# A change to a kernel

A Trainium2 kernel in Tile. Each change is traced through the code before it is run; then its result is given, and at the end why.

## The inputs

From the reference program:

~~~python
D_MODEL = 1024
BATCH = 1
SEQ = 128
DEPTH = 1
DEC_BATCH = 1
DEC_SEQ = 1024
PAST_LEN = 128
GRID_W = 64
D_RNN = 1024
N_LRU_HEADS = 4
LRU_HEAD_DIM = D_RNN // N_LRU_HEADS
LRU_C = 8.0
CONV_W = 4
CONV_LEFT = 2
CONV_RIGHT = 1
D_FNET = 512
N_FNET_GROUPS = 8
FNET_GROUP_DIM = D_FNET // N_FNET_GROUPS
N_IN = 2 * D_RNN + D_FNET + 2 * D_MODEL
D_FF = ((8 * D_MODEL + 3 * 256 - 1) // (3 * 256)) * 256
EPS = 1e-6
kernel_name = "hybrid_rglru_fnet_diffusion_step"
_drawn_inputs = setup_inputs
def setup_inputs(seed: int = 0) -> dict:
    key = jax.random.key(seed)
    ks = jax.random.split(key, 26)
    f32 = jnp.float32
    nrm = lambda k, s, sc: jax.random.normal(k, s, f32) * sc
    u = jax.random.uniform(ks[15], (DEPTH, 2, D_RNN), f32, minval=0.9, maxval=0.999)
    a0 = u ** (1.0 / LRU_C)
    lru_lambda = jnp.log(a0) - jnp.log1p(-a0)
    return {
        "x_prompt": nrm(ks[0], (BATCH, SEQ, D_MODEL), 1.0),
        "x_sample": nrm(ks[1], (DEC_BATCH, DEC_SEQ, D_MODEL), 1.0),
        "state_lru": nrm(ks[2], (DEC_BATCH, DEPTH, 2, D_RNN), 0.5),
        "c": nrm(ks[3], (DEC_BATCH, D_MODEL), 1.0),
        "c_ctx": nrm(ks[4], (D_MODEL,), 1.0),
        "norm1_g": 1.0 + nrm(ks[5], (DEPTH, D_MODEL), 0.02),
        "norm2_g": 1.0 + nrm(ks[6], (DEPTH, D_MODEL), 0.02),
        "ada_w": nrm(ks[7], (DEPTH, D_MODEL, 6 * D_MODEL), 0.02),
        "ada_b": nrm(ks[8], (DEPTH, 6 * D_MODEL), 0.02),
        "w_in": nrm(ks[9], (DEPTH, D_MODEL, N_IN), D_MODEL ** -0.5),
        "b_in": nrm(ks[10], (DEPTH, N_IN), 0.02),
        "conv_w": nrm(ks[11], (DEPTH, CONV_W, D_RNN), CONV_W ** -0.5),
        "conv_b": nrm(ks[12], (DEPTH, D_RNN), 0.02),
        "lru_wa": nrm(ks[13], (DEPTH, 2, N_LRU_HEADS, LRU_HEAD_DIM, LRU_HEAD_DIM), LRU_HEAD_DIM ** -0.5),
        "lru_ba": nrm(ks[14], (DEPTH, 2, D_RNN), 0.02),
        "lru_wx": nrm(ks[16], (DEPTH, 2, N_LRU_HEADS, LRU_HEAD_DIM, LRU_HEAD_DIM), LRU_HEAD_DIM ** -0.5),
        "lru_bx": nrm(ks[17], (DEPTH, 2, D_RNN), 0.02),
        "lru_lambda": lru_lambda,
        "w_lru_out": nrm(ks[18], (DEPTH, D_RNN, D_MODEL), D_RNN ** -0.5),
        "w_fnet_out": nrm(ks[19], (DEPTH, D_FNET, D_MODEL), D_FNET ** -0.5),
        "w_out": nrm(ks[20], (DEPTH, D_MODEL, D_MODEL), D_MODEL ** -0.5),
        "ffn_w_in": nrm(ks[21], (DEPTH, D_MODEL, 2 * D_FF), D_MODEL ** -0.5),
        "ffn_w_out": nrm(ks[22], (DEPTH, D_FF, D_MODEL), D_FF ** -0.5),
        "final_g": 1.0 + nrm(ks[23], (D_MODEL,), 0.02),
    }
def setup_inputs(seed=0):
    import zlib
    import numpy as np
    out = dict(_drawn_inputs(seed))
    spreads = {}
    factors = {'norm1_g': 4.608, 'norm2_g': 7.801, 'lru_ba': 8.0, 'lru_bx': 7.469, 'final_g': 2.907}
    for name, (base, spread) in spreads.items():
        noise = np.random.default_rng([zlib.crc32(name.encode()), seed]).standard_normal(out[name].shape)
        drawn = base * np.exp(spread * noise) if base else spread * noise
        out[name] = __import__('jax').numpy.asarray(drawn.astype(out[name].dtype))
    for name, factor in factors.items():
        out[name] = (out[name] * factor).astype(out[name].dtype)
    return out
~~~

## The kernel

This version passes the check below. Parts that the changes do not touch are left out, as marked.

~~~python
import math
import sys
from contextlib import ExitStack
import numpy as np
import concourse.bass as bass
import concourse.tile as tile
from concourse import mybir
from concourse._compat import with_exitstack
F32 = mybir.dt.float32
F32R = mybir.dt.float32r
AF = mybir.ActivationFunctionType
ALU = mybir.AluOpType
PSUM = bass.MemoryType.PSUM
DRAM = bass.MemoryType.DRAM
P = 128
D = 1024
KD = D // P
LAT = 1024
CTX = 128
T = LAT + CTX
CH = T // 3
H = T // 2
HC = H // 2
NPRE = 6
# ... lines 25 to 34 left out
_VECS = [("n1g", 8), ("n2g", 8), ("fg", 8), ("b_in", 36), ("cw", 32), ("cb", 8), ("ba", 16), ("bx", 16),
         ("lam", 16), ("st", 16), ("ada_b", 48), ("c", 16)]
# ... lines 37 to 42 left out
class Step:
    def __init__(self, t, pe, post=None, pieces=(), pre=None, before=None, quiet=False):
        self.t, self.pe, self.post, self.pieces, self.pre, self.before = t, pe, post, list(pieces), pre, before
        self.quiet, self.after = quiet, None
        self.cap = 3 - max(1, len(self.pieces))
@with_exitstack
def kernel_body(ctx: ExitStack, tc: tile.TileContext, xT, vecs, cbc, bfb, ada1, ada2, w_in, w_xf, gatew,
                         w_lru, w_fnet, w_fnq, w_out, w_uv, w_ff, w_ff2, dftc, dftx, identd, y_out, st_out):
    nc = tc.nc
    nc_v, nc_a, nc_p, nc_t, nc_s = nc.vector, nc.scalar, nc.gpsimd, nc.tensor, nc.sync
    cst = ctx.enter_context(tc.tile_pool(name="cst", bufs=1))
    lp = ctx.enter_context(tc.tile_pool(name="lp", bufs=4))
    tp = ctx.enter_context(tc.tile_pool(name="tp", bufs=NT))
    sm = ctx.enter_context(tc.tile_pool(name="sm", bufs=2))
    psa = ctx.enter_context(tc.tile_pool(name="psa", bufs=2, space=PSUM))
    dr = ctx.enter_context(tc.tile_pool(name="dr", bufs=1, space=DRAM))
    pools, open_pools = {}, {}
    def open_pool(key, *defs, **kw):
        for g in reversed(open_pools.pop(key, [])):
            g.__exit__(None, None, None)
        gs = [tc.tile_pool(name=n, bufs=b, reuse_waits="tile", **kw) for n, b in defs]
        for (n, _), g in zip(defs, gs):
            pools[n.rstrip("0123456789")] = g.__enter__()
        open_pools[key] = gs
    def close_pools():
        for key in list(open_pools):
            open_pool(key)
    scope = {"w": 0}
    def scope_w(n):
        scope["w"] = n
        open_pool("w", *([("wraw%d" % n, 4), ("who%d" % n, 5)] if n == 1 else [("wraw%d" % n, 3), ("whl%d" % n, 3)]))
    ctx.enter_context(tc.manual_schedule())
    scope_w(0)
    open_pool("z", ("psz0", 2), space=PSUM)
    held = []
    def live():
        held[:] = [t for t in held if sys.getrefcount(t) > 3]
        return len(held)
    def TT(name, dt=F32, shape=(P, T)):
        t = tp.tile(list(shape), dt, name=name, tag="T")
        held.append(t)
        return t
    def LL(name, shape=(P, T)):
        return lp.tile(list(shape), F32, name=name, tag="L")
    def Z(name="z"):
        return pools["psz"].tile([P, 3, 512], F32, name=name, tag="z")
    def G(name="g"):
        return pools["psg"].tile([P, 2, 512], F32, name=name, tag="g")
    def A(name="a"):
        return psa.tile([P, 512], F32, name=name, tag="a")
    gelu_d = dr.tile([KD, P, T], F32, name="gelu_d")
# ... lines 94 to 100 stand in the diff
    nc_s.dma_start(vec[:], vecs)
    ident = cst.tile([P, P], F32, name="ident")
    nc_s.dma_start(ident[:], identd)
    adaw = {}
    def ada_load(q):
        adaw[q] = []
        for k in range(0, KD, 2):
            t = TT(f"ada{q}_{k}", shape=(P, 2, 512))
            nc_s.dma_start(t[:], ada1[q, k // 2])
            adaw[q].append(t)
    x = []
    def x_load(*ks):
        for k in ks:
            t = TT(f"x{k}")
            nc_s.dma_start(t[:], xT[k])
            x.append(t)
    ada_load(0)
    def V(name, i=0, n=1):
        return vec[:, VOFF[name] + i:VOFF[name] + i + n]
    ones = cst.tile([P, P], F32, name="ones")
    nc_v.memset(ones, 1.0)
    omean = cst.tile([P, 2], F32, name="omean")
    nc_v.memset(omean, 1.0 / D)
    epst = cst.tile([P, 1], F32, name="epst")
    nc_v.memset(epst, EPS)
    stt = cst.tile([P, 16], F32, name="stt")
    s1 = cst.tile([P, 2, 8], F32, name="s1")
    b1 = cst.tile([P, 2, 8], F32, name="b1")
# ... lines 129 to 142 left out
    state = {"dma": 0, "prep": 0}
    raws, hls = {}, {}
    class Item:
        def __init__(self, dma, prep, scope):
            self.dma, self.prep, self.scope = dma, prep, scope
# ... lines 148 to 158 left out
    def piece_prep(i):
        if isinstance(pieces[i], Item):
            hls[i] = pieces[i].prep()
            return
        r = raws.pop(i)
        h = pools["whl"].tile([P, 2, 1024], F32R, name="hl", tag="hl")
        nc_a.copy(h[:, 0], r)
# ... lines 166 to 169 left out
    def advance(dma_to, prep_to):
        end = next((i for i in range(state["prep"], len(pieces)) if scopes[i] != scope["w"]), len(pieces))
        prep_to = min(prep_to, end)
        dma_to = min(dma_to, end)
        while state["prep"] < prep_to:
            if state["dma"] <= state["prep"]:
                piece_dma(state["dma"])
                state["dma"] += 1
            piece_prep(state["prep"])
            state["prep"] += 1
        while state["dma"] < dma_to:
            piece_dma(state["dma"])
            state["dma"] += 1
    woven = []
    def weave():
        for f in woven.pop(0) if woven else ():
            f()
    def mm3(ps, hl, wk, ks, xhi, xlo, first, last):
        for k in ks:
            weave()
# ... lines 190 to 192 left out
            for i, (w, xx) in enumerate(passes):
# ... lines 194 to 196 left out
    def split(src, hi, lo, eng=None):
        (eng or nc_v.tensor_copy)(hi, src)
        nc_v.tensor_sub(lo, src, hi.bitcast(F32))
# ... lines 200 to 205 left out
    def stat_mean(acc, *spans):
        st = A("st")
        for t, (a, _, _, _) in enumerate(q for s in spans for q in token_tiles(*s)):
            nc_t.matmul(st[:, 2 * t:2 * t + 2], acc[:, a:a + P], omean[:], start=True, stop=True)
        return st
    def stat_rsqrt(st, n):
        r = sm.tile([P, 18], F32, name="r", tag="r")
        nc_a.activation(r[:, :2 * n], st[:, :2 * n], AF.Sqrt, bias=epst[:])
# ... lines 214 to 218 left out
    def stat_bcast(rr, dst, skip=None):
        for t, o in enumerate(dst):
# ... lines 221 to 226 left out
    def softplus():
        sp = LL("sp", (P, 144))
# ... lines 229 to 232 left out
        nc_v.tensor_tensor(na, nl, lam, op=ALU.min)
# ... lines 234 to 236 left out
        nc_v.tensor_scalar(e2, ey, 2.0, None, op0=ALU.add)
# ... lines 238 to 250 left out
        nc_v.tensor_scalar(pm, nl, 0.0, None, op0=ALU.max)
        nc_v.scalar_tensor_tensor(spp, ser, 2.0, pm, op0=ALU.mult, op1=ALU.add)
        nc_v.tensor_scalar(spn, spp, -8.0, None, op0=ALU.mult)
        nc_v.tensor_scalar(spp, spp, 8.0, None, op0=ALU.mult)
    hhi, hlo = [None] * KD, [None] * KD
    def ada_split(q):
        hl = []
        for j in range(4):
# ... lines 259 to 261 left out
            nc_a.copy(hi, raw)
# ... lines 263 to 273 left out
    def to_row(ps, n):
        row = LL("row", (P, 512))
        nc_a.copy(row[:4, :n], ps[:4, :n])
# ... lines 277 to 296 left out
    def make_xs(k):
        xshi[k] = TT(f"xshi{k}", F32R)
        xslo[k] = TT(f"xslo{k}", F32R)
        for v, sl in enumerate((slice(0, LAT), slice(LAT, T))):
            nc_a.mul(xshi[k][:, sl], x[k][:, sl], s1[:, v, k:k + 1])
        for v, sl in enumerate((slice(0, LAT), slice(LAT, T))):
            nc_v.scalar_tensor_tensor(xslo[k][:, sl], x[k][:, sl], s1[:, v, k:k + 1], xshi[k][:, sl].bitcast(F32),
                                      op0=ALU.mult, op1=ALU.subtract)
    def make_h(k):
        nc_a.activation(x[k][:, :LAT], x[k][:, :LAT], AF.Identity, bias=b1[:, 0, k:k + 1], scale=s1[:, 0, k:k + 1])
        nc_a.activation(x[k][:, LAT:], x[k][:, LAT:], AF.Identity, bias=b1[:, 1, k:k + 1], scale=s1[:, 1, k:k + 1])
        hhi[k] = TT(f"hhi{k}", F32R)
        hlo[k] = TT(f"hlo{k}", F32R)
        split(x[k], hhi[k], hlo[k], nc_a.copy)
    bg = []
    def drain(n=0):
        while len(bg) > n:
            bg.pop(0)[0]()
    def zpost_sigmoid_spill(dst, bi):
        def post(ps, m):
            s = TT("sg")
            nc_a.activation(v3(s[:]), ps[:, :, :CH], AF.Sigmoid, bias=V("b_in", bi + m))
            nc_p.dma_start(dst[m], s[:])
            cost["A"] += 1.3
        return post
    def zstep(piece, post, m, hi=None, lo=None, free=False):
        box = {}
        def pe(hl):
# ... lines 325 to 327 left out
            if free:
                (hi or hhi).clear()
                (lo or hlo).clear()
        return Step(11.75, pe, lambda: post(box["ps"], m), [piece])
    def yr_post(ps, m):
        s = TT("gel")
        nc_a.activation(v3(s[:]), ps[:, :, :CH], AF.Gelu_apprx_tanh, bias=V("b_in", 8 + m))
        nc_p.dma_start(gelu_d[m], s[:])
# ... lines 336 to 346 left out
    def ada_tasks():
        def load(n):
            t = LL("adar", (P, 1024))
# ... lines 350 to 362 left out
        def fin():
# ... lines 364 to 369 left out
            env.clear()
        return [(start, 4.8, 0)] + [((lambda n=n: dot(n)), 0, 2.6) for n in range(32)] + [(fin, 0, 1.0)]
    xc, xchi, xclo = {}, {}, {}
    def xr_post(ps, b):
        xp = LL("xp", (P, 1158))
        for o in (0, 1026, 1156):
            nc_p.memset(xp[:, o:o + 2], 0.0)
# ... lines 377 to 380 left out
        ac = LL("ac", (P, 1158))
        cw = [V("cw", 8 * k + b) for k in range(4)]
        nc_a.activation(ac[:, :1154], xp[:, :1154], AF.Identity, bias=V("cb", b), scale=cw[0])
# ... lines 384 to 392 left out
        split(t, xchi[b], xclo[b])
        cost["A"] += 3.2
        cost["D"] += 6.3
    def gate_steps(b):
        box = {}
        steps = []
        hd = b // 2
        for g in range(4):
# ... lines 401 to 407 left out
            def post(g=g):
                t = TT(f"g{b}_{g}")
# ... lines 410 to 414 left out
                if g == 3:
                    bg.extend(lru_tasks(b, box))
# ... lines 417 to 419 left out
            steps.append(Step(2.95, pe, post, [gatew[b // 2, b % 2]] if g == 0 else [], quiet=g < 3))
        return steps
    def lru_tasks(b, box):
# ... lines 423 to 426 left out
        def f_load():
            e["gel"] = LL("gelr")
            nc_s.dma_start(e["gel"][:], gelu_d[b])
        def f_exp(d):
            a[d] = TT(f"a{b}{d}")
            nc_a.activation(a[d], r[d], AF.Exp, scale=spn[:, 8 * d + b:8 * d + b + 1])
        def f_tanh(d):
            nc_a.activation(r[d], r[d], AF.Tanh, scale=spp[:, 8 * d + b:8 * d + b + 1])
        def f_ix(d):
            nc_v.tensor_mul(gi[d], gi[d], xc[b])
        def f_sq(d):
            sq[d] = TT(f"sq{b}{d}")
            (nc_p, nc_v)[d].tensor_mul(sq[d], a[d], a[d])
# ... lines 440 to 443 left out
        def f_scan(d):
            nc_v.tensor_mul(r[d], r[d], gi[d])
            h0 = V("st", 8 * d + b)
            if d == 0:
                nc_v.tensor_tensor_scan(sq[d][:, :LAT], a[d][:, :LAT], r[d][:, :LAT], h0, op0=ALU.mult, op1=ALU.add)
                nc_v.tensor_tensor_scan(sq[d][:, LAT:], a[d][:, LAT:], r[d][:, LAT:], 0.0, op0=ALU.mult, op1=ALU.add)
                nc_v.tensor_copy(stt[:, b:b + 1], sq[d][:, T - 1:T])
            else:
# ... lines 452 to 455 left out
                nc_v.tensor_tensor_scan(rv(sq[d], LAT, T), rv(a[d], LAT, T), rv(r[d], LAT, T), 0.0,
# ... lines 457 to 460 left out
        def f_p():
            nc_v.tensor_mul(sq[0], sq[0], e["gel"])
            nc_p.dma_start(p_d[b], sq[0][:])
            del xc[b]
            for q in (a, sq, r, gi):
                q.clear()
            box.clear()
            e.clear()
        seq = [(f_load, 0, 0)]
        for f, ca, cd in ((f_exp, 1.35, 0), (f_tanh, 1.35, 0), (f_ix, 0, 1.35), (f_sq, 0, 0.7), (f_m2, 0, 1.35),
                          (f_sqrt, 1.3, 0), (f_scan, 0, 3.1)):
            for d in range(2):
                seq.append(((lambda f=f, d=d: f(d)), ca, cd))
        seq.append((f_rec, 0, 1.35))
        seq.append((f_p, 0, 1.35))
        return seq
# ... lines 477 to 480 left out
    def xf_before():
        drain()
# ... lines 483 to 489 left out
    def xf_step(hf):
        box = {}
        def pe(hl):
            zs = [Z(), Z()]
            box["zs"] = zs
            for t in range(9):
                weave()
# ... lines 497 to 517 left out
        def post():
            out((6, 8))
            box.clear()
        return Step(23.5, pe, post, [w_xf[hf, 0], w_xf[hf, 1]], before=xf_before if hf == 0 else None)
    def dft_a(ct):
        c0 = (ct % 2) * P
        def part(q):
# ... lines 525 to 534 left out
            for c in range(2):
                o = uv[:, c, 4 * q:4 * q + 4, :].rearrange("p (e r) w -> p e r w", e=2)
                (nc_v.tensor_copy if c else nc_a.copy)(o, pv[:, c])
# ... lines 538 to 548 left out
    def dft_b(ct):
        def part(q):
# ... lines 551 to 565 left out
            nc_a.copy(dst[:m, :, 0:2, o * 64:o * 64 + 64], pv[:m, :n, :, 0:64])
# ... lines 567 to 574 left out
    def dft_c(pair, odd):
        def grid_part():
            f = F[pair, odd] = LL("F", (P, 2, NF))
# ... lines 578 to 586 left out
            for h in range(2):
                (nc_v.tensor_copy if h else nc_a.copy)(
# ... lines 589 to 592 left out
        def rest_part():
            f = F.pop((pair, odd))
# ... lines 595 to 601 left out
            if odd:
                seq = [(dx[:, 136 + 62 * (1 - t):264 + 62 * (1 - t)], uc[:, 2 * pair + t, C2:]) for t in range(2)]
                seq += [(dx[:, 326 + 2 * (1 - t):454 + 2 * (1 - t)], uc[:, 2 * pair + t, :C2]) for t in range(2)]
            else:
                seq = [(dc[:, 388 + 64 * (1 - t):516 + 64 * (1 - t)], uc[:, 2 * pair + t, :C2]) for t in range(2)]
            for i, (w, xx) in enumerate(seq):
                nc_t.matmul(o, w, xx, start=(i == 0), stop=(i == len(seq) - 1))
# ... lines 609 to 618 left out
            split(f, fhi[i], flo[i], nc_a.copy)
            if odd:
                for q in range(2):
                    del fx["va", pair, q]
                if pair == 1:
                    fx.clear()
                    x_, r = nyq["x"], nyq.pop("f")
                    nc_a.copy(x_[:72], r[:72])
# ... lines 627 to 630 left out
    def nyq_before():
        nyq["x"] = TT("nqx", F32R, (P, 2, NF))
        nyq["f"] = TT("nqf", F32, (P, 2, NF))
        nc_p.memset(nyq["f"][:72], 0.0)
        r = nyq["r"] = LL("nqr", (P, 1024))
        nc_p.memset(r[:72], 0.0)
        for o in (0, 32, 64):
            nc_s.dma_start(r[o:o + 8], w_fnq)
    def nyq_weights():
        r = nyq.pop("r")
        w = nyq["w"] = TT("nqw", F32R, (P, 1024))
        nc_a.copy(w[:72], r[:72])
# ... lines 643 to 645 left out
    lbox = {}
    def load_l(key, src, new=None):
        t = (new or LL)("ld")
        nc_s.dma_start(t[:], src)
        lbox[key] = t
    ob_op = {}
    def ob_item(m):
# ... lines 653 to 656 left out
        def prep():
            if m % 2 == 0:
                ob_op[m // 2] = pools["whl"].tile([P, 2, 1024], F32R, name="hl", tag="hl")
            h, r = ob_op[m // 2], box.pop("r")
            s = LL("fe", (P, 512))
# ... lines 662 to 664 left out
            nc_a.copy(h[:, 0, o], s)
# ... lines 666 to 669 left out
        return Item(dma, prep, 0)
    def ob_steps(m):
        box = {}
        def part(odd, hl):
            w = ob_op[m // 2]
            ps = box["ps"]
            for k in range(2):
                for i, (we, x_) in enumerate(((0, fhi), (0, flo), (1, fhi))):
# ... lines 678 to 688 left out
        def post_e():
            box["e"] = TT("eb", shape=(P, 2, NF))
            nc_a.copy(box["e"], box["ps"][:, :2, :NF])
            cost["A"] += 0.8
        def pe_o(hl):
            part(1, hl)
            if m % 2 == 1:
                del ob_op[m // 2]
            if m == KD - 1:
                fhi.clear()
                flo.clear()
                nyq.clear()
        def post_o():
            g = TT("gbob")
            sb = lbox.pop(("sgb", m))
            ps, eb = box["ps"], box["e"]
            n = LAT + C2
            rows = ps[:, :2, :8 * NW].rearrange("p h (r w) -> p h r w", w=NW)
            er = eb[:, :, :8 * NW].rearrange("p h (r w) -> p h r w", w=NW)
            nc_a.copy(g[:, :LAT].rearrange("p (h r w) -> p h r w", h=2, w=64)[:, :, :, 0:NW], rows)
            nc_a.copy(g[:, LAT:n].rearrange("p (h n) -> p h n", h=2), ps[:, :2, 8 * NW:NF])
            g3 = g[:, :LAT].rearrange("p (r w) -> p r w", w=64)
            for h, r0, r1, to in ((0, 1, 8, slice(15, 8, -1)), (1, 0, 8, slice(8, 0, -1)), (0, 0, 1, slice(0, 1))):
                nc_v.scalar_tensor_tensor(g3[:, to, 63:32:-1], er[:, h, r0:r1, 1:32], 2.0, rows[:, h, r0:r1, 1:32],
                                          op0=ALU.mult, op1=ALU.subtract)
            gx = g[:, LAT:]
            for h, a, b in ((0, 1, NC), (1, NC, CTX - C2 + 1)):
                o = 8 * NW - h * NC
# ... lines 717 to 723 stand in the diff
        return (Step(1.95, pe_e, post_e, [ob_item(m), ob_item(m + 1)] if m % 2 == 0 else []),
                Step(1.65, pe_o, post_o))
    def sgb_load(*ms):
        for m in ms:
            load_l(("sgb", m), sgb_d[m], TT)
    phi, plo = [None] * KD, [None] * KD
    def p_tasks():
        def f(k):
            t = TT("pl")
            nc_s.dma_start(t[:], p_d[k])
            lbox["p", k] = t
        def g(k):
            if k + 2 < KD:
                f(k + 2)
            phi[k] = TT(f"phi{k}", F32R)
            plo[k] = TT(f"plo{k}", F32R)
            split(lbox.pop(("p", k)), phi[k], plo[k], nc_a.copy)
        return [((lambda: (f(0), f(1))), 0, 0)] + [((lambda k=k: g(k)), 1.2, 1.4) for k in range(KD)]
    mx = [[None] * KD, [None] * KD]
    def oa_post(ps, m):
        s = lbox.pop(("sga", m))
        q = lbox.pop(("gbob", m))
        nc_v.tensor_mul(v3(s[:]), ps[:, :, :CH], v3(s[:]))
        nc_v.tensor_add(s, s, q)
        for h in range(2):
            sc = s[:, h * H:(h + 1) * H]
            t = mx[h][m] = TT("mx", F32R, (P, 2, H))
            nc_a.copy(t[:, 0], sc)
            nc_v.tensor_sub(t[:, 1], sc, t[:, 0].bitcast(F32))
        cost["D"] += 4.2
        cost["A"] += 1.4
    x2 = [None] * KD
    acc2 = {}
    def resid(dst, ps, gq, m, src, lo, hi):
        e = min(hi, LAT)
        nc_v.scalar_tensor_tensor(dst[:, lo:e], ps[:, :e - lo], mods[:, gq, 0, m:m + 1], src[:, lo:e],
                                  op0=ALU.mult, op1=ALU.add)
        if e < hi:
            nc_v.scalar_tensor_tensor(dst[:, e:hi], ps[:, e - lo:hi - lo], mods[:, gq, 1, m:m + 1], src[:, e:hi],
                                      op0=ALU.mult, op1=ALU.add)
    def resid2(dst, ps, gq, m, src):
        nc_v.scalar_tensor_tensor(dst[:, :768].rearrange("p (c n) -> p c n", c=2), ps[:, 0:2, :CH],
                                  mods[:, gq, 0, m:m + 1], src[:, :768].rearrange("p (c n) -> p c n", c=2),
                                  op0=ALU.mult, op1=ALU.add)
    def accum_sq(m, lo, hi, add, new=None):
        if lo not in acc2:
            if "a" not in acc2:
                acc2["a"] = LL("acc2")
            acc2[lo] = True
            nc_a.activation(acc2["a"][:, lo:hi], x2[m][:, lo:hi], AF.Square)
        else:
            s = (new or LL)("sq2", shape=(P, hi - lo))
            nc_a.activation(s, x2[m][:, lo:hi], AF.Square)
# ... lines 777 to 782 stand in the diff
                    nc_t.matmul(ps[:, c, :HC], w(e, k), xx[:, c * HC:(c + 1) * HC],
                                start=(first and i == 0 and j == 0), stop=(last and i == len(ks) - 1 and j == 2), skip_group_check=not first)
    def two(ap):
        return ap.rearrange("p (c n) -> p c n", c=2)
    def wo_step(m, half):
        box = {}
        lo = half * H
        def pe(hl):
            if half == 0:
                w = hl[0]
                if m >= 5:
                    lbox["wo", m] = w
            else:
                w = lbox.pop(("wo", m)) if m >= 5 else hl[0]
            ps = box["ps"] = G()
            mm_half(ps, lambda e, k: w[:, e, k * P:(k + 1) * P], range(KD), lambda k: (mx[half][k][:, 0], mx[half][k][:, 1]))
            if m == (4 if half else KD - 1):
# ... lines 800 to 805 stand in the diff
            if half == 0:
                x2[m] = TT(f"x2_{m}")
                nc_v.scalar_tensor_tensor(two(x2[m][:, :H]), ps[:, :, :HC], mods[:, 0, 0, m:m + 1], two(src[:, :H]),
                                          op0=ALU.mult, op1=ALU.add)
            else:
                e = LAT - H - HC
                for v, c, a, n in ((0, 0, 0, HC), (0, 1, 0, e), (1, 1, e, HC - e)):
                    o = c * HC + a
                    nc_v.scalar_tensor_tensor(x2[m][:, H + o:H + o + n], ps[:, c, a:a + n], mods[:, 0, v, m:m + 1],
                                              src[:, o:o + n], op0=ALU.mult, op1=ALU.add)
            nc_p.dma_start(x2_d[m][:, lo:lo + H], x2[m][:, lo:lo + H])
            accum_sq(m, lo, lo + H, nc_v.tensor_add)
            cost["D"] += 1.7
            cost["A"] += 0.8
        def pre():
            t = LL("ld", (P, H))
            nc_s.dma_start(t[:], xT[m][:, lo:lo + H])
            lbox["x", m, half] = t
        return Step(6.4, pe, post, [] if half and m >= 5 else [w_out[m]], pre=pre)
    bop, b22, thi, tlo = [None] * KD, [None] * 4, [None] * KD, [None] * KD
    nb = {}
    spans2 = (((0, H),), ((H, LAT), (LAT, T)))
    def norm2_sum(half):
        st = stat_mean(acc2["a"], *spans2[half])
        nb["rr"] = stat_rsqrt(st, 5)
    def norm2_bcast(half):
        if half == 0:
            z = G("bc")
            flat = z[:].rearrange("p c n -> p (c n)")
            nb["bc"] = [flat]
        else:
            nb["bc"] = [A("bc")[:], A("bc")[:]]
        dst, skip = [], []
        for s, o in zip(spans2[half], nb["bc"]):
            for _, c, a, n in token_tiles(*s):
                dst.append(o[:, a - s[0]:a - s[0] + n])
                skip.append(c)
        stat_bcast(nb["rr"], dst, skip)
    def norm2_scale(k, half):
        for v, (s, bc) in enumerate(zip(spans2[half], nb["bc"])):
            o = x2[k][:, s[0]:s[1]]
            nc_v.scalar_tensor_tensor(o, o, s2[:, v, k:k + 1], bc[:, :s[1] - s[0]], op0=ALU.mult, op1=ALU.mult)
    def norm2_shift(k, half):
        for v, s in enumerate(spans2[half]):
            o = x2[k][:, s[0]:s[1]]
# ... lines 851 to 888 stand in the diff
                return bop[k][:, 0], bop[k][:, 1]
            if name == "B21":
                return bop[k + 4][:, 0], bop[k + 4][:, 1]
            if name == "B22":
                return b22[k][:, 0], b22[k][:, 1]
            q, c = {"T1": (k, 0), "T3": (k, 1), "T4": (k + 4, 0), "T2": (k + 4, 1)}[name]
            return thi[q][:, c], tlo[q][:, c]
        return f
    shi, slo = {}, {}
    fbox = {}
    class Unit:
        pass
    unit_of = {}
    def unit_items(j, rest):
        un = unit_of[j]
        ho = lambda: pools["who"].tile([P, 2, 512], F32R, name="ho", tag="ho")
        def load(both):
            un.a1 = raw_tile()
            nc_s.dma_start(un.a1[:], w_uv[j])
            if both:
                un.a2 = raw_tile()
                nc_s.dma_start(un.a2[:], w_uv[NJ + j])
        def parts(src):
            h = ho()
            nc_a.copy(h[:, 0], src)
            nc_v.tensor_sub(h[:, 1], src, h[:, 0].bitcast(F32))
            cost["A"] += 0.6
            cost["D"] += 0.7
            return h
        def s2_():
            un.x = LL("sx", (P, 1024))
            nc_v.tensor_add(un.x[:, 0:512], un.a2[:, 0:512], un.a2[:, 512:])
            nc_v.tensor_sub(un.x[:, 512:], un.a1[:, 0:512], un.a2[:, 0:512])
            nc_v.tensor_sub(un.a2[:, 0:512], un.x[:, 0:512], un.a1[:, 0:512])
            cost["D"] += 2.1
            return parts(un.a2[:, 0:512])
        def s4_():
# ... lines 926 to 940 left out
        s2 = [Item((lambda: load(True)) if rest else no, s2_, 1)]
        tail = [Item(no, lambda: parts(un.x[:, 512:]), 1), Item(no, lambda: parts(un.x[:, 0:512]), 1),
                Item(no, lambda: parts(un.a2[:, 512:]), 1), Item(no, s4_, 1)]
        return s2 + tail if rest else head + s2 + a12 + tail
    def unit_steps(j, rest=None, W=None):
        un = unit_of.setdefault(j, Unit())
        items = unit_items(j, rest)
        sps = {}
        def product(name, grp, x, first):
            def pe(hl):
                if first:
                    setattr(un, grp, G())
                w = hl[0]
                mm_half(getattr(un, grp), lambda e, k: w[:, e, k * P:(k + 1) * P], range(4), x_of(x), first)
            return pe
        def ps(grp):
            return getattr(un, grp)[:, :, :HC]
        def e1():
            un.w1 = W()
            nc_a.copy(two(un.w1[:, 0:H]), ps("al"))
            cost["A"] += 0.7
        def e2():
            nc_a.activation(two(un.w1[:, H:T]), ps("al"), AF.Silu)
            un.al = None
            cost["A"] += 0.8
        def e6():
            nc_v.tensor_add(two(un.w1[:, 0:H]), ps("be"), two(un.w1[:, 0:H]))
            un.be = None
            cost["D"] += 0.75
        def e7():
            un.w2 = LL("w2")
            nc_v.tensor_add(two(un.w2[:, 0:H]), ps("ga"), two(un.w1[:, 0:H]))
            cost["D"] += 0.75
        def e5():
            nc_v.tensor_add(two(un.w2[:, H:T]), ps("de"), two(un.w2[:, 0:H]))
            cost["D"] += 0.75
        def e4():
            nc_v.tensor_add(two(un.w2[:, 0:H]), ps("ga"), two(un.w1[:, 0:H]))
            un.ga = None
            nc_v.tensor_mul(un.w1[:, H:T], un.w1[:, H:T], un.w2[:, 0:H])
            nc_p.dma_start(s_d[j][:, 0:H], un.w1[:, H:T])
            cost["D"] += 1.5
        def e3():
            nc_v.tensor_add(two(un.w1[:, 0:H]), ps("de"), two(un.w1[:, 0:H]))
            un.de = None
            nc_a.activation(un.w1[:, 0:H], un.w1[:, 0:H], AF.Silu)
            nc_v.tensor_mul(un.w2[:, H:T], un.w2[:, H:T], un.w1[:, 0:H])
            nc_p.dma_start(s_d[j][:, H:T], un.w2[:, H:T])
            un.w1 = un.w2 = None
            cost["D"] += 1.5
            cost["A"] += 0.8
        todo = {"P1": ("al", "B11", True, e1), "P6": ("be", "T2", True, e6), "P2": ("al", "B21", False, e2),
                "P7": ("ga", "T3", True, e7), "P5": ("de", "T1", True, e5), "P4": ("ga", "T4", False, e4),
                "P3": ("de", "B22", False, e3)}
        order = ["P1", "P2"] if rest is None else ["P6", "P7", "P5", "P4", "P3"] if rest else list(todo)
        for n, item in zip(order, items):
            grp, x, first, post = todo[n]
            st = Step(3.2, product(n, grp, x, first), post, [item])
            st.cap = 3
            sps[n] = st
        return sps
    def s_load(j):
        t = LL("sld")
        nc_s.dma_start(t[:], s_d[j])
        fbox["u", j] = t
    def s_split(j):
        shi[j] = TT("shi", F32R)
        slo[j] = TT("slo", F32R)
        split(fbox.pop(("u", j)), shi[j], slo[j], nc_a.copy)
        cost["D"] += 1.3
        cost["A"] += 1.3
    def fo_step(gi, m):
# ... lines 1013 to 1022 left out
        def post():
            resid2(x2[m], box["ps"], 3, m, x2[m])
            resid(x2[m], box["ps"][:, 2, :], 3, m, x2[m], 768, T)
# ... lines 1026 to 1034 left out
        def pre():
            if gi == 0:
                x2[m] = TT(f"x2_{m}")
                nc_s.dma_start(x2[m][:], x2_d[m])
        return Step(1.47 * n, pe, post, [w_ff[gi - 1, m // 2] if n == 4 else w_ff2[m // 4]] if m % per == 0 else [],
                    pre=pre)
    SPANS = ((640, T), (0, CH), (CH, 640))
    def last_step(si, ms):
# ... lines 1043 to 1045 left out
        def pe(hl):
            if hl:
# ... lines 1048 to 1051 left out
                split(r, wh, wl, nc_a.copy)
# ... lines 1053 to 1055 left out
            order = [(j, b, m) for j in js for b, m in enumerate(ms)]
            if si > 0:
                order = [(j, b, m) for b, m in enumerate(ms) for j in js]
            for j, b, m in order:
                if si == 2 and ms[0] == 3 and j == js[0] and m == ms[1]:
                    nb["rr"] = stat_sum(acc2["a"], *SPANS[1])
# ... lines 1062 to 1064 left out
                for i, (ww, xx) in enumerate(((whi, shi[j]), (whi, slo[j]), (wlo, shi[j]))):
                    nc_t.matmul(ps[:, b, :hi - lo], ww, xx[:, lo:hi], start=(j == js[0] and i == 0),
                                stop=(j == js[-1] and i == 2))
        def post():
            for b, m in enumerate(ms):
                resid(x2[m], box["ps"][:, b, :], 3, m, x2[m], lo, hi)
            for m in ms:
                accum_sq(m, lo, hi, nc_v.tensor_add if (si == 2 and m > 5) or (si == 1 and m > 5) else nc_p.tensor_add, TT)
# ... lines 1073 to 1078 left out
    def final_out(si, groups=((0,), (1,), (2,), (3,), (4,), (5,), (6,), (7,)), bc=None):
        lo, hi = SPANS[si]
        bc = nb["bc"] if bc is None else bc
        for ks in groups:
            t = TT("yt", shape=(P, len(ks), hi - lo))
            for i, k in enumerate(ks):
                nc_v.scalar_tensor_tensor(t[:, i], x2[k][:, lo:hi], V("fg", k), bc[:, :hi - lo], op0=ALU.mult,
                                          op1=ALU.mult)
            nc_s.dma_start(y_out[ks[0]:ks[-1] + 1, :, lo:hi].rearrange("k p n -> p k n"), t[:])
    steps = []
    for m in range(KD):
        steps.append(zstep(w_in[8 + m], yr_post, m))
    gbp = zpost_sigmoid_spill(sgb_d, 28)
    gap = zpost_sigmoid_spill(sga_d, 20)
    gs = [zstep(w_in[28 + m], gbp, m) for m in range(KD)] + [zstep(w_in[20 + m], gap, m, free=m == KD - 1) for m in range(KD)]
    def g():
        return gs.pop(0)
    steps += [g() for _ in range(4)]
    for hd in range(4):
        steps.append(zstep(w_in[2 * hd], xr_post, 2 * hd))
        steps.append(zstep(w_in[2 * hd + 1], xr_post, 2 * hd + 1))
        steps.append(g())
        steps.extend(gate_steps(2 * hd))
        steps.append(g())
        steps.extend(gate_steps(2 * hd + 1))
# ... lines 1104 to 1107 left out
    one = lambda fs: [[f] for f in fs]
    steps += [xf0, xf1]
    xf1.before = lambda: woven.extend(one(da[0] + da[1][:4]))
    tail = gs[:]
    gs.clear()
    tail[0].before = lambda: nyq_before() or woven.extend([[da[1][4], db[0][0]]] + one(db[0][1:] + db[1] + da[2][:2]))
    tail[1].before = lambda: woven.extend(one(da[2][2:4]) + [[da[2][4], da[3][0]]] + one(da[3][1:4])
                                                         + [[da[3][4], dc[0][0][0]], [dc[0][0][1], nyq_weights]])
    tail[2].before = lambda: woven.extend(one(dc[0][1] + db[2] + db[3]))
    tail[3].before = lambda: woven.extend(one(dc[1][0] + dc[1][1]))
    steps += tail
    ob = [ob_steps(m) for m in range(KD)]
    ob[0][0].before = lambda: (open_pool("z", ("psg0", 3), space=PSUM), drain())
    pt = [f for f, _, _ in p_tasks()]
    ob[5][0].after = pt[0]
    tail[3].cap = 4
    ob[0][0].pre = lambda: sgb_load(0, 1, 2)
    for m in range(KD):
        ob[m][0].cap = 4 if m < 2 else 2
        if 0 < m < 6:
            ob[m][0].pre = lambda m=m: sgb_load(m + 2)
        if m > 4:
            ob[m][1].after = pt[m - 4]
    steps.append(ob[0][0])
    for m in range(1, KD):
        steps += [ob[m][0], ob[m - 1][1]]
    steps.append(ob[-1][1])
# ... lines 1135 to 1141 stand in the diff
    wo1 = [wo_step(m, 0) for m in range(KD)]
    wo1[0].before = lambda: open_pool("z", ("psg1", 3), space=PSUM)
    wo1[6].cap, wo1[7].cap = 1, 0
    steps += wo1
    wo2 = [wo_step(m, 1) for m in (7, 6, 5, 0, 1, 2, 3, 4)]
    wo2[0].cap, wo2[1].cap = 0, 1
    wo2[1].before = lambda: norm2_sum(0)
# ... lines 1149 to 1159 stand in the diff
    for i, (j, n) in enumerate(order):
# ... lines 1161 to 1178 stand in the diff
                p2(hl)
                bop[:] = [None] * KD
                for q in GRPS[0]:
                    s_load(q)
                    s_split(q)
            def last_p3(hl):
                p3(hl)
                b22[:] = [None] * 4
                hl.clear()
                hls.clear()
                scope_w(2)
                advance(state["prep"] + 2, state["prep"] + 1)
            def last_p4(hl):
                p4(hl)
                thi[:] = [None] * KD
                tlo[:] = [None] * KD
            us["P2"].pe, us["P3"].pe, us["P4"].pe = last_p2, last_p3, last_p4
        steps += us.values()
    for gi, js in enumerate(GRPS):
        if gi + 1 < len(GRPS):
            for m in range(KD):
                steps.append(fo_step(gi, m))
            if gi == 0:
                steps[-KD].before = lambda: open_pool("z", ("psz2", 2), space=PSUM)
            continue
        for si in range(3):
            ss = [last_step(si, ms) for ms in ((0, 1, 2), (3, 4, 5), (6, 7))]
            if si == 0:
                ss[0].before = acc2.clear
            elif si == 1:
                ss[1].before = lambda: nb.update(rr=stat_sum(acc2["a"], *SPANS[0]))
                q1 = ss[1].pe
                ss[1].pe = lambda hl, p1=q1: (p1(hl), final_bcast(0))
                ss[2].before = lambda: final_out(0)
            else:
                q1 = ss[1].pe
                ss[1].pe = lambda hl, p1=q1: (p1(hl), final_bcast(1))
                ss[2].before = lambda: final_out(1, [(0, 1), (2, 3)])
            steps += ss
    ends = []
    for s in steps:
        pieces.extend(s.pieces)
        ends.append(len(pieces))
    past = False
    for q in pieces:
        past = past or isinstance(q, Item) and q.scope == 1
        scopes.append(q.scope if isinstance(q, Item) else 2 if past else 0)
    advance(2, 0)
# ... lines 1227 to 1231 left out
    def square(k):
        if k == 0:
            accs["a"] = LL("acc")
            nc_a.activation(accs["a"], x[0], AF.Square)
        else:
            sq = LL("sq")
            nc_a.activation(sq, x[k], AF.Square)
            (nc_p if k < 6 else nc_v).tensor_add(accs["a"], accs["a"], sq)
    def bias_row(q0):
        ps = A("bw")
        for q in (q0, q0 + 1):
            n = 0
            for k in range(KD):
                for i in range(2):
                    nc_t.matmul(ps[:4, (q - q0) * P:(q - q0 + 1) * P], b4[:, k, :], hls[q][:, i, k * P:(k + 1) * P],
# ... lines 1247 to 1249 left out
    def bias_cols(q0, row):
        tr = to_cols(row, 256)
        for q in (q0, q0 + 1):
            nc_v.tensor_scalar(bz[:, q, :], tr[:, 2 * (q - q0):2 * (q - q0) + 2], V("b_in", 8 + q), None, op0=ALU.add)
    def block_out(q, t):
        for v, sl in enumerate((slice(0, LAT), slice(LAT, T))):
            nc_a.activation(t[:, sl], t[:, sl], AF.Gelu_apprx_tanh, bias=bz[:, q, v:v + 1])
        nc_p.dma_start(gelu_d[q], t[:])
# ... lines 1258 to 1265 left out
    advance(2, 2)
# ... lines 1267 to 1284 left out
    advance(4, 3)
    st = stat_mean(accs["a"], (0, T))
    zc = []
    for q in range(2):
        zc.append(TT("zc"))
        nc_a.copy(v3(zc[q][:]), zz[q][:, :, :CH])
    rr = stat_rsqrt(st, 9)
# ... lines 1292 to 1297 left out
    for c in range(3):
        a = A("bc")
        stat_bcast(rr[:, 6 * c:6 * c + 6], [a[:, t * P:(t + 1) * P] for t in range(3)])
        nc_a.copy(bct[:, c * CH:(c + 1) * CH], a[:, :CH])
# ... lines 1302 to 1311 left out
    advance(5, 4)
    for k in range(KD):
# ... lines 1314 to 1318 left out
        if k == 3:
# ... lines 1320 to 1324 left out
            advance(7, 6)
# ... lines 1326 to 1333 left out
    zc.clear()
    zz.clear()
    accs.clear()
    del hls[3], bct, rr, st, row
    bg.append((softplus, 0, 5.0))
    bg.extend(ada_tasks())
    tP = 0.0
    cost["A"] = cost["D"] = 10.0
    for i in range(4, len(steps)):
        s = steps[i]
        if i + 1 < len(steps) and steps[i + 1].pre is not None and not getattr(steps[i + 1], "pd", False):
            steps[i + 1].pd = True
            steps[i + 1].pre()
        prep_to = ends[i] + s.cap
        advance(prep_to + (5 if scope["w"] == 1 else 2), prep_to)
        if s.before is not None:
            s.before()
        hl = [hls[q] for q in range(ends[i] - len(s.pieces), ends[i])]
# ... lines 1352 to 1359 left out
        while bg and ((not s.quiet and max(cost["A"], cost["D"]) < tP - MARGIN) or live() > NT - 4):
            f, ca, cd = bg.pop(0)
            f()
            cost["A"] += ca
            cost["D"] += cd
# ... lines 1365 to 1370 left out
        steps[i] = None
    nc_p.dma_start(st_out, stt[:])
    bc = nb["bc"]
    st = stat_mean(acc2["a"], SPANS[2])
    final_out(1, [(4, 5)], bc)
    nb["rr"] = stat_rsqrt(st, 2)
# ... lines 1377 to 1396 left out
    return dftc.astype(np.float32), dftx.astype(np.float32), np.eye(P, dtype=np.float32)
# ... lines 1398 to 1400 left out
def _cols(v):
    v = np.asarray(v).reshape(-1, P)
    return v.T
def kernel(**inputs):
# ... lines 1405 to 1410 left out
    xT = xs.T.reshape(KD, P, T)
# ... lines 1412 to 1416 left out
        c2.reshape(2, KD, P).transpose(2, 1, 0).reshape(P, 16)], axis=1)
    aw = g["ada_w"][0]
    ada1 = aw[:, :2048].reshape(4, 2, P, 2, 4, 256).transpose(4, 0, 2, 1, 3, 5).reshape(4, 4, P, 2, 512)
    ada2 = aw.T.reshape(6, 8, P, D)
# ... lines 1421 to 1449 left out
    for i, shape in enumerate([(KD, P, T), (P, 16)]):
# ... lines 1451 to 1454 left out
    yT = r.results[0]["out_0_dram"].reshape(D, T)
    y = np.ascontiguousarray(yT.T)
    st = r.results[0]["out_1_dram"].reshape(P, 2, KD).transpose(1, 2, 0).reshape(1, 1, 2, D)
    return (y[LAT:].reshape(1, CTX, D), y[:LAT].reshape(1, LAT, D), np.ascontiguousarray(st))
~~~

## The check

Each version is built for the chip and then run in the instruction-level simulator with its race detector on. The run must end, and the outputs must be finite and agree with the reference within bounds. A version can fail by a data race, a semaphore race, a deadlock, NaN or inf, wrong values, a read of memory that it has not written, or a refusal by the build. The simulator fills memory that was never written with NaN and refuses most reads of bytes that still belong to an earlier tile. Tile gives a tile its slot at its first write; tiles of one tag take their slots in the order in which the code first writes them, while other ready work may be reordered; a deadlock over slots is found when the kernel is built. The race detector takes semaphore waits and drains, with what follows from them, as order. Queue order serves between TensorE's matmuls and transposes, except in the row-tile case below; on another engine it does not order a compute instruction's write after an earlier compute instruction's read, whatever the distance. It also counts as data races, when nothing orders them, two engines on one PSUM bank and 32-partition quadrant, reads included; two matmuls from different row tiles of one tiling mode into one bank and quadrant; and two Pool instructions in which different Q7 cores both read or both write the same 16 partitions, the cores being counted from each operand's start partition. A wait on an engine's compute instruction covers its earlier compute instructions. Most reads of SBUF or PSUM bytes last written under another tensor's name are refused, padding included.

## Change 1, to the kernel above

~~~diff
--- before.py
+++ after.py
@@ -94,7 +94,6 @@
     p_d = dr.tile([KD, P, T], F32, name="p_d")
     sga_d = dr.tile([KD, P, T], F32, name="sga_d")
     sgb_d = dr.tile([KD, P, T], F32, name="sgb_d")
-    gbob_d = dr.tile([KD, P, T], F32, name="gbob_d")
     x2_d = dr.tile([KD, P, T], F32, name="x2_d")
     s_d = dr.tile([NJ, P, T], F32, name="s_d")
     vec = cst.tile([P, NV], F32, name="vec")
@@ -717,7 +716,7 @@
                 nc_v.scalar_tensor_tensor(gx[:, CTX - a:CTX - b:-1], eb[:, h, o + a:o + b], 2.0, ps[:, h, o + a:o + b],
                                           op0=ALU.mult, op1=ALU.subtract)
             nc_v.tensor_mul(g, g, sb)
-            nc_p.dma_start(gbob_d[m], g[:])
+            lbox["gbob", m] = g
             cost["A"] += 0.9
             cost["D"] += 2.7
             box.clear()
@@ -777,6 +776,7 @@
             add(acc2["a"][:, lo:hi], acc2["a"][:, lo:hi], s)
     def mm_half(ps, w, ks, xs, first=True, last=True):
         for i, k in enumerate(ks):
+            weave()
             xhi, xlo = xs(k)
             for j, (e, xx) in enumerate(((0, xhi), (0, xlo), (1, xhi))):
                 for c in range(2):
@@ -800,6 +800,7 @@
                 mx[half][:] = [None] * KD
                 if half:
                     scope_w(1)
+                    advance(state["prep"] + 6, state["prep"] + 3)
         def post():
             src = lbox.pop(("x", m, half))
             ps = box["ps"]
@@ -851,38 +852,47 @@
             nc_a.activation(o, o, AF.Identity, bias=mods[:, 1, v, k:k + 1])
     def norm2_tasks0():
         def f(k):
-            norm2_scale(k, 0)
+            if k == 0:
+                norm2_scale(0, 0)
             t = bop[k] = TT("b1", F32R, (P, 2, H))
             o = x2[k][:, :H]
             nc_a.activation(t[:, 0], o, AF.Identity, bias=mods[:, 1, 0, k:k + 1])
+            if k + 1 < KD:
+                norm2_scale(k + 1, 0)
             nc_v.scalar_tensor_tensor(t[:, 1], o, mods[:, 1, 0, k:k + 1], t[:, 0].bitcast(F32), op0=ALU.add,
                                       op1=ALU.subtract)
             norm2_shift(k, 0)
-        return [((lambda k=k: f(k)), 1.6, 1.6) for k in (1, 5, 2, 6, 3, 7, 0, 4)]
+        return [((lambda k=k: f(k)), 1.6, 1.6) for k in range(KD)]
     def norm2_tasks1():
-        def f(q):
+        def scale(q):
             for k in (q, q + 4):
                 norm2_scale(k, 1)
                 norm2_shift(k, 1)
-            b12, b2 = x2[q][:, H:], x2[q + 4][:, H:]
             t = b22[q] = TT("b22", F32R, (P, 2, H))
-            nc_a.copy(t[:, 0], b2)
+            nc_a.copy(t[:, 0], x2[q + 4][:, H:])
+        def t2(q):
+            b12, b2, t = x2[q][:, H:], x2[q + 4][:, H:], b22[q]
             nc_v.tensor_sub(x2[q][:, :H], b12, x2[q][:, :H])
             nc_v.tensor_sub(b12, b2, b12)
             nc_v.tensor_sub(t[:, 1], b2, t[:, 0].bitcast(F32))
-        def g(q):
-            b2 = x2[q + 4][:, H:]
             nc_v.tensor_sub(b2, b2, x2[q][:, :H])
-            nc_v.tensor_sub(x2[q + 4][:, :H], x2[q + 4][:, :H], b2)
-            for k in (q, q + 4):
-                thi[k] = TT("thi", F32R, (P, 2, H))
-                tlo[k] = TT("tlo", F32R, (P, 2, H))
-                split(two(x2[k][:]), thi[k], tlo[k][:], nc_a.copy)
-                x2[k] = None
-        out = []
-        for q in (1, 2, 3, 0):
-            out += [((lambda q=q: f(q)), 2.7, 4.1), ((lambda q=q: g(q)), 2.3, 4.3)]
-        return out
+            thi[q + 4], tlo[q + 4] = [TT(n, F32R, (P, 2, H)) for n in ("thi", "tlo")]
+            nc_a.copy(thi[q + 4][:, 1], b2)
+        def t2_lo(q):
+            nc_v.tensor_sub(tlo[q + 4][:, 1], x2[q + 4][:, H:], thi[q + 4][:, 1].bitcast(F32))
+        def t13(q):
+            thi[q], tlo[q] = [TT(n, F32R, (P, 2, H)) for n in ("thi", "tlo")]
+            split(two(x2[q][:]), thi[q], tlo[q][:], nc_a.copy)
+            x2[q] = None
+        def t4(q):
+            o = x2[q + 4][:, :H]
+            nc_v.tensor_sub(o, o, x2[q + 4][:, H:])
+            split(o, thi[q + 4][:, 0], tlo[q + 4][:, 0], nc_a.copy)
+            x2[q + 4] = None
+        seq = [(scale, 0), (scale, 1), (t2, 0), (scale, 2), (t2_lo, 0), (t2, 1), (scale, 3), (t2_lo, 1), (t2, 2),
+               (t2_lo, 2), (t2, 3), (t2_lo, 3)] + [(t13, q) for q in range(4)] + [(t4, q) for q in range(4)]
+        us = {scale: 1.8, t2: 3.0, t2_lo: 0.75, t13: 1.35, t4: 1.5}
+        return [((lambda f=f, q=q: f(q)), 0.0, us[f]) for f, q in seq]
     def x_of(name):
         def f(k):
             if name == "B11":
@@ -1135,7 +1145,7 @@
     oa = []
     for m in range(KD):
         s = zstep(w_lru[m], oa_post, m, phi, plo, m == KD - 1)
-        s.pre = lambda m=m: (load_l(("sga", m), sga_d[m]), load_l(("gbob", m), gbob_d[m]))
+        s.pre = lambda m=m: load_l(("sga", m), sga_d[m])
         oa.append(s)
     oa[0].before = lambda: ([f() for f in pt[4:]], open_pool("z", ("psz1", 2), space=PSUM))
     steps += oa
@@ -1149,11 +1159,17 @@
     p1 = wo2[1].pe
     wo2[1].pe = lambda hl: (p1(hl), norm2_bcast(0))
     wo2[2].before = lambda: (bg.extend(norm2_tasks0()), drain(7))
-    for q, n in ((3, 5), (4, 4), (5, 3), (6, 2), (7, 0)):
+    for q, n in ((3, 5), (4, 3), (5, 1), (6, 0)):
         wo2[q].before = lambda n=n: drain(n)
     for q in wo2:
         q.quiet = True
     steps += wo2
+    spent = [0.0]
+    def quota(us):
+        while bg and spent[0] < us:
+            f, _, cd = bg.pop(0)
+            f()
+            spent[0] += cd
     pu = [unit_steps(j, None, (lambda: TT("w1")) if j > 1 else (lambda: LL("w1"))) for j in range(NPRE)]
     order = [(0, 1), (1, 1), (0, 2), (1, 2), (2, 1), (3, 1), (2, 2), (4, 1), (3, 2), (5, 1), (4, 2), (5, 2)]
     pre_items = {}
@@ -1161,18 +1177,19 @@
         st = pu[j][f"P{n}"]
         st.quiet = True
         if i == 0:
-            q0 = st.pe
-            st.pe = lambda hl, p=q0: (p(hl), norm2_sum(1))
+            st.before = lambda: woven.extend([[], [], [], [lambda: norm2_sum(1)]])
         elif i == 1:
-            q0 = st.pe
-            st.pe = lambda hl, p=q0: (p(hl), norm2_bcast(1))
+            st.before = lambda: woven.extend([[], [], [lambda: norm2_bcast(1)], []])
             st.after = lambda: bg.extend(norm2_tasks1())
-        elif i < 10:
-            st.before = lambda n=9 - i: drain(n)
+        else:
+            st.before = lambda i=i: quota(2.5 * (i - 1))
         steps.append(st)
-    steps[-1].before = drain
     for j in range(NJ):
         us = unit_steps(j, j < NPRE, lambda: TT("w1"))
+        if j == 0:
+            for n, name in enumerate(("P6", "P7", "P5", "P4")):
+                us[name].quiet = True
+                us[name].before = lambda n=n: quota((27.5, 31.0, 34.0, 99.0)[n])
         if j == NJ - 1:
             p2, p3, p4 = us["P2"].pe, us["P3"].pe, us["P4"].pe
             def last_p2(hl):
~~~

### Trace

**Step 1. Hunks in order.**
- The DRAM tile `gbob_d` goes. `post_o` stores `lbox["gbob", m] = g`, so eight tag "T" tiles stay in SBUF until `oa_post`.
- `mm_half` gains `weave()` per k.
- The last `wo2` product adds `advance(state["prep"] + 6, state["prep"] + 3)` after `scope_w(1)` (pools wraw, who).
- `norm2_tasks0` runs in order 0..7 and scales k+1 early (PSUM tile "bc", tag g).
- `norm2_tasks1` becomes 20 tasks over x2, b22, thi, tlo (tag T).
- `oa` pre loads only sga.
- `wo2` drains become 4, 3, 1, 0. `norm2_sum(1)` and `norm2_bcast(1)` are woven. `quota` paces the pre-unit steps and P6, P7, P5, P4 of unit 0.

**Step 2. Who writes gbob before its read?** `post_o` finishes `nc_v.tensor_mul(g, g, sb)` and then stores g. `oa_post` pops it and runs `nc_v.tensor_add(s, s, q)`. All `ob` steps precede `oa`, the key is the same, and both are [P, T]. The DMA that read g is gone, and so is its reload, so no wait is lost. The printed lines show no remaining user of `gbob_d`.

**Step 3. Tag T slots in `oa`.** phi and plo take 16. After post m there are 2(m+1) mx tiles and 7-m gbob tiles. For m=0 that is 16+2+7=25; m=3: 16+8+4=28; m=6: 16+14+1=31. At m=7 the last matmuls release phi and plo before the final mx writes. The peak is 31. sga is in tag L. The definition of NT is left out, so the bound on it is formed in step 8.

**Step 4. Does the woven work fall where its data exists?** P1 of unit 0 calls `mm_half` over `range(4)`, so the fourth entry runs `norm2_sum(1)` at k=3, after every `accum_sq` of the second half. P1 of unit 1 runs `norm2_bcast(1)` at k=2, and `rr` is then set. Both write psa banks while the open group is in psg, so `has_written` of that group is not cleared: the Trainium skill's PSUM page limits the clear to the written bank. Any leftovers in `woven` would be used up by the 64 `weave()` calls of the eight `oa` products.

**Step 5. The early advance.** It comes after the last matmuls of m=4. The items in order are P1 of 0, P1 of 1, P2 of 0, P2 of 1, P1 of 2, P1 of 3. Three who tiles fit in 5. The raw loads belong to at most units 0..3, which is 4 wraw slots, if P2 reuses a1; the lines of the item list are left out. The normal lookahead is `prep_to + 5`, and this one is 3 past prep, so it asks no more.

**Step 6. `norm2_tasks0`.** f(0) scales 0, writes t[:,0], scales 1, writes t[:,1], shifts 0. f(3) scales 4. f(7) scales none. Each k is scaled once, before its own activation. `wo2[6]` drains to 0, before `norm2_bcast(1)` replaces `nb["bc"]`. All bop tiles exist before P1 of unit 0. This closes.

**Step 7. Values and order in `norm2_tasks1`.** T1 = b12 - b11, T3 = b2 - b12, t[:,1] is taken from b2 before b2 -= T1, and T4 = o - T2. These are the old formulas. Cumulative cost: 1.8, 3.6, 6.6, 8.4, 9.15, 12.15, 13.95, 14.7, 17.7, 18.45, 21.45, 22.2, then t13 at 23.55, 24.9, 26.25, 27.6, then t4 at 29.1, 30.6, 32.1, 33.6. `quota(25)` at i=11 ends after t13(2). P6 asks for 27.5 and gets t13(3), P7 gets t4(0..2), P5 gets t4(3). T2 is ready for P6, T3 for P7, T1 for P5, T4 for P4. The reads are covered.

**Step 8. How large can NT be?** A T slot is 1152·4 = 4608 bytes. lp has 4 tiles of 1158·4 = 4632, at least 18528 bytes. In scope 1, `a1` is sliced over 1024 fp32 columns (4096 bytes) ×4, and who is 4096×5: together 36864. The skill's SBUF page gives about 208 KiB usable, 212992 bytes. (212992 - 18528 - 36864)/4608 = 34.2, before cst. At NT=34 the rest is 928 bytes. vec holds at least 228 columns (912 bytes), and ident and ones are 512 each, so 34 does not fit. NT is at most 33.

**Step 9. Do the T tiles of the new task order fit in 33?** bop (8) is kept until `last_p2`, and b22 (4) until the last unit. `t2` adds thi and tlo [q+4] without freeing any x2. After `t2_lo(3)`: bop 8 + x2 8 + b22 4 + thi/tlo 8 = 28. Each `t13(q)` writes two new tiles and only then drops `x2[q]`; x2[4..7] stay until `t4`. At t13(3), before x2[3] is free: 8 + 4 + 5 x2 + 8 + 6 + 2 = 33, without any w1.

Units 2..5 take `TT("w1")`, written in e1 at i=4, 5, 7, 9 and read until their P4 and P3 much later. On the paced schedule t13(3) runs after all four, giving 37.

**Step 10. Does the loop's pressure valve help?** `live() > NT - 4` pops tasks early. With NT=33 the limit is 29. Live after each step: i=2: 18; i=3: 20; i=4: 22 with w1; i=5: 25; i=6: 26; i=7: 28, and 29 with w1. At i=9 `t2(3)` makes 31, above 29, so t13(0) is popped: 33 at its peak, 32 after. t13(1) then asks for 34. With NT=32 the limit is 28: i=7 reaches 29, t2(3) makes 31, and t13(0) asks for 33. Popping early does not lower the demand, since at least two w1 tiles exist by then: 33+2 = 35.

Could the write wait for a release? The next releases are x2[4..7], whose last reads are in `t4`. Those ACT and DVE instructions stand behind the blocked `split` under `manual_schedule`. The w1 releases are later still. This is a cycle.

The old pair order freed x2[q] and x2[q+4] within each g(q): its last pair peaks at 8+4+12+2+2 = 28, or 29 for its second split, plus 3 w1 = 32. That fits a bound of 33.

**Step 11. Weighing.** The gbob residency (31), the weaving, the quotas and the arithmetic close. The tag T demand of the reordered tasks, with the w1 tiles that are live by then, exceeds any NT that SBUF can hold alongside the scope 1 pools. A slot wait that only later instructions can satisfy is met when the kernel is built, so the forecast is a deadlock over slots.

Verdict before the run: it deadlocks (chance of passing: 13 in 100).

### Result

The version deadlocked.

~~~text
DeadlockException: Deadlock detected!
Tile wr_8026 (needed by I-8027, InstDMACopy from kernel.py::917) is waiting for a slot of tag 'wr' (without tag= or offset=, a tile's tag is its name) of pool 'wraw1' (bufs=4); all of that tag's slots are held by wr_7645, wr_7647, wr_7835, wr_7837.
Tile tlo_7878 (needed by I-7880, InstTensorTensor from kernel.py::198) is waiting for a slot of tag 'T' of pool 'tp' (bufs=33); all of that tag's slots are held by b1_7049, b1_7117, b1_7122, b1_7188, b1_7193, b1_7259, b1_7264, b1_7327, b22_7570, b22_7580, b22_7657, b22_7735, thi_7614, thi_7694, thi_7770, thi_7844, thi_7873, thi_7877, tlo_7615, tlo_7695, tlo_7771, tlo_7845, tlo_7874, w1_7684, w1_7722, w1_7798, x2_1_6528, x2_2_6590, x2_3_6652, x2_4_6714, x2_5_6776, x2_6_6833, x2_7_6890.
If the tiles on a line above must be live at the same time, raise bufs= for their tag or give some of them another tag.
  line 1469, in kernel: with _tile.TileContext(nc) as tc:
~~~

## Trying a fix

Steps 9 and 10 found it. The 33 held T tiles are 8 b1, 4 b22, 7 x2, 6 thi, 5 tlo and 3 w1; tlo_7878 is the 34th, for t13(1). The wr_8026 wait follows from it. A repair must free x2[4..7] before t13.

~~~diff
--- before.py
+++ after.py
@@ -891,5 +891,5 @@
             x2[q + 4] = None
         seq = [(scale, 0), (scale, 1), (t2, 0), (scale, 2), (t2_lo, 0), (t2, 1), (scale, 3), (t2_lo, 1), (t2, 2),
-               (t2_lo, 2), (t2, 3), (t2_lo, 3)] + [(t13, q) for q in range(4)] + [(t4, q) for q in range(4)]
+               (t2_lo, 2), (t2, 3), (t2_lo, 3)] + [(t4, q) for q in range(4)] + [(t13, q) for q in range(4)]
         us = {scale: 1.8, t2: 3.0, t2_lo: 0.75, t13: 1.35, t4: 1.5}
         return [((lambda f=f, q=q: f(q)), 0.0, us[f]) for f, q in seq]
@@ -1190,5 +1190,5 @@
             for n, name in enumerate(("P6", "P7", "P5", "P4")):
                 us[name].quiet = True
-                us[name].before = lambda n=n: quota((27.5, 31.0, 34.0, 99.0)[n])
+                us[name].before = lambda n=n: quota((27.5, 34.0, 34.0, 99.0)[n])
         if j == NJ - 1:
             p2, p3, p4 = us["P2"].pe, us["P3"].pe, us["P4"].pe
~~~

t4 allocates nothing and drops four x2 tiles, so 28 falls to 24. The last t13 then peaks at 12+1+14+2 = 29; four w1 make exactly 33. Nothing is spare, but every needed release comes earlier in the code. The costs still sum to 33.6, so quota 34.0 finishes T3 and T1 before P7. A race or a slot wait hidden behind the first fault is the remaining risk. Chance of passing: 82 in 100.

The patched version passed the check.

The patched version passed, which bears out the cause; it was not run on a chip. Both hunks ran together, so neither is proven alone. The patch cures the fault. It gives up T1 and T3 before T4, and the staging from P7 on: all tasks are now issued before P7, while the quotas up to P6 stay. "A repair must free x2[4..7] before t13" is too strong: freeing each pair of x2 tiles in turn, as before the change, also lowers the demand.

## Why change 1 failed

The check states that a tile gets its slot at its first write; that a slot returns only after its holder's last use is how the message's list of holders reads. A write that needs one slot more than bufs can wait only for a release that does not hang on that write or on work that stands behind it. Here the waiting subtraction itself holds back the release of its own source. Before the change, each pair gave back both x2 tiles before the next pair took its own.

On a chip. The build stops while the instructions are being ordered, so no program exists and nothing reaches a chip.

The trace in hindsight. The forecast was right, and steps 9 and 10 decided it: "t13(1) then asks for 34" is exactly the 34th tile refused.

False in step 1: "`wo2` drains become 4, 3, 1, 0". The diff has `(3, 5), (4, 3), (5, 1), (6, 0)`, so they become 5, 3, 1, 0; the forecast does not rest on it.

False in step 10: "The next releases are x2[4..7]". At `t13(1)` the next is `x2[1]`, blocked by its own split. Step 10's 35 counts "at least two w1 tiles"; the message shows three.

Step 8's derived bound, at most 33, is confirmed by bufs=33. Step 9's 37 on the paced schedule is never reached, as step 10 saw.

Step 5 rested on left-out item lines. The patched version leaves the wraw pool and the early advance as they were and passes, so the 'wr' wait was a knock-on. Step 3 counts only `oa`, leaving the gbob tiles during `ob` uncounted; the build raised no deadlock there.

To carry over. When a task list is reordered so that all tiles of one stage are allocated before the sources are dropped, sum the live tiles of the shared tag at each step, with the extra tiles taken before each release and those of interleaved steps. Compare the peak with bufs, and check whether the release hangs on the write that is waiting.
